# A change to a kernel

A Trainium2 kernel in Tile. Each change is traced through the code before it is run; then its result is given, and at the end why.

## The inputs

From the reference program:

~~~python
D_MODEL = 1024
BATCH = 1
SEQ = 256
DEPTH = 2
HEAD_DIM = 64
N_Q_HEADS = 8
N_KV_HEADS = 2
Q_PER_KV = N_Q_HEADS // N_KV_HEADS
ATTN_WIDTH = N_Q_HEADS * HEAD_DIM
KV_WIDTH = N_KV_HEADS * HEAD_DIM
N_BRANCH = 3
SSM_WIDTH = D_MODEL - ATTN_WIDTH
SSM_GROUP = 16
N_SSM_GROUPS = SSM_WIDTH // SSM_GROUP
SSM_STATE = 64
MIX_WIDTH = ATTN_WIDTH + SSM_WIDTH
PROJ_WIDTH = ATTN_WIDTH + 6 * KV_WIDTH + N_BRANCH * N_Q_HEADS + SSM_WIDTH
CMP_LEN = 32
CMP_STRIDE = 16
SLC_LEN = 64
N_SEL = 16
WINDOW = 512
Q_BLOCK = 128
DT_MIN = 1e-3
DT_MAX = 1e-1
D_FF = 2816
N_EXPERTS = 8
TOP_K = 2
N_DENSE = (DEPTH + 1) // 2
N_MOE = DEPTH // 2
DEEPNORM_ALPHA = (2.0 * DEPTH) ** 0.25
DEEPNORM_BETA = (8.0 * DEPTH) ** -0.25
LN_EPS = 1e-5
RMS_EPS = 1e-6
kernel_name = 'hybrid_nsa_s5_moe_deepnorm_block'
~~~

The reference program's inputs, by name, type and shape:

~~~text
x: float32 [1, 256, 1024]
c: float32 [1, 1024]
w_in: float32 [2, 1024, 1816]
cmp_pos_k: float32 [2, 32, 64]
cmp_pos_v: float32 [2, 32, 64]
cmp_w1_k: float32 [2, 32, 64, 64]
cmp_w2_k: float32 [2, 64, 64]
cmp_w1_v: float32 [2, 32, 64, 64]
cmp_w2_v: float32 [2, 64, 64]
ssm_a_re: float32 [2, 32, 64]
ssm_a_im: float32 [2, 32, 64]
ssm_log_dt: float32 [2, 32]
ssm_b_re: float32 [2, 32, 64, 16]
ssm_b_im: float32 [2, 32, 64, 16]
ssm_c_re: float32 [2, 32, 16, 64]
ssm_c_im: float32 [2, 32, 16, 64]
ssm_d: float32 [2, 32, 16]
ssm_w_glu: float32 [2, 512, 512]
norm_attn: float32 [2, 512]
norm_ssm: float32 [2, 512]
w_out: float32 [2, 1024, 1024]
ada_w: float32 [2, 1024, 6144]
ada_b: float32 [2, 6144]
ln_g: float32 [2, 2, 1024]
ln_b: float32 [2, 2, 1024]
ffn_w_gate: float32 [1, 1024, 2816]
ffn_w_up: float32 [1, 1024, 2816]
ffn_w_down: float32 [1, 2816, 1024]
moe_router: float32 [1, 1024, 8]
moe_w_gate: float32 [1, 8, 1024, 2816]
moe_w_up: float32 [1, 8, 1024, 2816]
moe_w_down: float32 [1, 8, 2816, 1024]
~~~

## The kernel

This version passes the check below. Parts that the changes do not touch are left out, as marked.

~~~python
import math
from contextlib import ExitStack
import concourse.bass as bass
import concourse.tile as tile
from concourse import mybir
from concourse.masks import make_identity
F32 = mybir.dt.float32
F32R = mybir.dt.float32r
BF = mybir.dt.bfloat16
I32 = mybir.dt.int32
U32 = mybir.dt.uint32
AF = mybir.ActivationFunctionType
OP = mybir.AluOpType
# ... lines 14 to 16 left out
KT = 8
SEQ = 256
NT = 2
DEPTH = 2
ALPHA = (2.0 * DEPTH) ** 0.25
D_FF = 2816
NB = D_FF // 256
NEXP = 8
LN_EPS = 1e-5
RMS_EPS = 1e-6
NEG = -1.0e30
# ... lines 28 to 37 stand in the diff
TAPS = {}
class Trunk:
    def __init__(self, tc, ctx, io):
        self.tc, self.nc, self.ctx, self.io = tc, tc.nc, ctx, io
        self.cp = ctx.enter_context(tc.tile_pool(name="const", bufs=1))
        self.rawp = ctx.enter_context(tc.tile_pool(name="raw", bufs=4))
        self.act = ctx.enter_context(tc.tile_pool(name="act", bufs=1))
        self.ps = ctx.enter_context(tc.tile_pool(name="ps", bufs=1, space=PSUM))
# ... lines 46 to 49 left out
    def bank(self, tag="B"):
        return self.ps.tile([128, 512], F32, tag=tag, name="bank" + tag, bufs={"A": 2, "B": 3, "C": 2, "D": 1}[tag])
# ... lines 52 to 63 left out
    def split(self, src, dst_view=None, m=512, into=None):
        nc = self.nc
        H, L = into or (self.mx.tile([128, self.wide], F32R, tag=n, name=n, bufs=self.nhl)[:, :m] for n in "HL")
        if dst_view is None and len(src.shape) == 3:
# ... lines 68 to 70 left out
        nc.scalar.activation(Hv, src, AF.Copy)
# ... lines 72 to 78 left out
    def consts(self):
        nc, cp = self.nc, self.cp
        self.ident = cp.tile([128, 128], F32, name="ident")
        make_identity(nc, self.ident)
        self.identb = cp.tile([128, 128], BF, name="identb")
        nc.vector.tensor_copy(self.identb, self.ident)
        self.ones = cp.tile([128, 128], F32, name="ones")
        nc.vector.memset(self.ones, 1.0)
        self.mhalf = cp.tile([128, 1], F32, name="mhalf")
        nc.vector.memset(self.mhalf, -0.5)
        stage = self.mx.tile([128, 8, 128], F32, tag="qT", name="stage", bufs=1)
        self.stage = stage
        zz = stage[:, 6, :]
        nc.vector.memset(zz, 0.0)
# ... lines 93 to 99 stand in the diff
        for tt in range(NT):
            nc.gpsimd.affine_select(out=self.kmask[:, tt, :], in_=zz[:, 0:16], compare_op=OP.is_ge,
                                    fill=NEG, base=128 * tt - 31, pattern=[[-16, 16]],
                                    channel_multiplier=1)
        self.bm = cp.tile([128, 8], F32, name="bm")
        nc.vector.tensor_reduce(self.bm, self.ident.rearrange("p (h n) -> p h n", h=8),
                                axis=AX.X, op=OP.add)
    def params(self):
        nc, cp, io = self.nc, self.cp, self.io
        self.mod = [cp.tile([128, 48], F32, name=f"mod{l}") for l in range(DEPTH)]
# ... lines 110 to 114 left out
        first = self.ada_unit(0, 0, 0)
        ldt = cp.tile([16, 2, 2], F32, name="ldt")
# ... lines 117 to 121 left out
        self.early = [first, self.ada_unit(0, 0, 1)]
# ... lines 123 to 132 left out
        self.mod = [cp.tile([128, 48], F32, name=f"mod{l}") for l in range(DEPTH)]
        pt = self.bank("C")
        nc.tensor.transpose(pt[:, :8], stc, self.ident[:8, :8])
        cc = cp.tile([128, 8], F32, name="cc")
        nc.vector.tensor_copy(cc, pt[:, :8])
# ... lines 138 to 144 stand in the diff
        nc.tensor.transpose(pt[:, :96], stb, self.ident[:96, :96])
        self.adab = cp.tile([128, 96], F32, name="adab")
        nc.vector.tensor_copy(self.adab, pt[:, :96])
        v = self.adab.rearrange("p (l a s k) -> p l a s k", l=2, a=2, s=3)
        for l in range(DEPTH):
            nc.vector.tensor_scalar(v[:, l, :, 1:3, :], v[:, l, :, 1:3, :], 1.0, None, op0=OP.add)
        yield
        self.par = cp.tile([128, 3, DEPTH, 16], F32, name="par")
        for l in range(DEPTH):
            nc.vector.tensor_copy(stg[0:16, l].rearrange("q (e p) -> q e p", e=2),
                                  ldt[:, l].unsqueeze(2).to_broadcast([16, 2, 64]))
            pt = self.bank("C")
# ... lines 157 to 163 left out
        for l in range(DEPTH):
            pt = self.bank("C")
            nc.tensor.transpose(pt[:, :92], stg[:92, l], self.ident[:92, :92])
            pc = cp.tile([128, 44], F32, name=f"pcol{l}")
            nc.vector.tensor_copy(pc, pt[:, 48:92])
            nc.vector.tensor_scalar(pc[:, 36:40], pc[:, 36:40], 0.25, None, op0=OP.mult)
            self.pcol.append(pc)
        pt = self.bank("C")
        nc.tensor.transpose(pt[:, :64], stn, self.ident[:64, :64])
        self.lnc = cp.tile([128, 2, 4, 8], F32, name="lnc")
# ... lines 174 to 178 left out
    def ada(self, l, ds, early=()):
        nc = self.nc
        pt = self.bank("D")
        for k in range(KT):
            t = early[k] if k < len(early) else self.ada_unit(l, ds, k)
            for q in range(4):
                nc.tensor.matmul(pt[32 * q:32 * q + 32, :], self.cpad[:, k, :], t[:, 512 * q:512 * q + 512],
                                 start=(k == 0), stop=(k == KT - 1))
            yield
        sb = self.mx.tile([128, 512], F32, tag="asb", name="asb", bufs=1)
        nc.scalar.activation(sb, pt, AF.Copy)
# ... lines 190 to 196 left out
    def ada_v(self, l, units):
        nc = self.nc
        for u in units:
            t = self.raw().rearrange("p (k n) -> p k n", k=KT)
            nc.sync.dma_start(t, self.io["ada_w"][l][:, 256 * u:256 * u + 256].rearrange("(k p) n -> p k n", p=128))
            acc = self.mx.tile([128, 256], F32, tag="asb", name="acc", bufs=1)
            for k in range(KT):
                c = self.cpad[:, k, 0:1]
                if k == 0:
                    nc.vector.tensor_scalar(acc, t[:, k], c, None, op0=OP.mult)
                else:
                    nc.vector.scalar_tensor_tensor(acc, t[:, k], c, acc, op0=OP.mult, op1=OP.add)
            pt = self.bank("D")
            for i in range(2):
                nc.tensor.matmul(pt[:, i:i + 1], acc[:, 128 * i:128 * i + 128], self.ones[:, 0:1], start=True, stop=True)
            c = slice(2 * u, 2 * u + 2)
            nc.vector.tensor_add(self.mod[l][:, c], pt[:, 0:2], self.adab[:, 48 * l + 2 * u:48 * l + 2 * u + 2])
            yield
    def gate_row(self, l, i, g=None):
        nc = self.nc
        g = self.act.tile([128, D], F32, tag="grow", name="grow") if g is None else g
        for hf in range(2):
            pt = self.bank("D")
            for q in range(4):
                col = 24 * i + 16 + 4 * hf + q
# ... lines 222 to 224 left out
            nc.scalar.activation(g[:, 512 * hf:512 * hf + 512], pt, AF.Copy)
        return g
    def ab_cols(self, l, i):
# ... lines 228 to 233 left out
        A = self.act.tile([128, 8], F32, tag="colA", name="colA", bufs=2)
        B = self.act.tile([128, 8], F32, tag="colB", name="colB", bufs=2)
        nc.vector.tensor_mul(A, self.lnc[:, 0, n, :], sc)
        nc.vector.tensor_mul(B, self.lnc[:, 1, n, :], sc)
        nc.vector.tensor_add(B, B, sh)
        return A, B
    def modulate(self, z, A, B, keep=None):
        nc = self.nc
        if keep is None:
            HL = self.act.tile([128, 2, KT, SEQ], F32R, tag="hHL", name="hHL")
            H, L = HL[:, 0], HL[:, 1]
        for k2 in range(KT // 2):
# ... lines 246 to 250 left out
            if keep is None:
                h = self.t2([128, 2, SEQ])
            else:
                h = keep[:, 2 * k2:2 * k2 + 2, :]
            for a in range(2):
                k = 2 * k2 + a
                src = pt[:, 256 * a:256 * a + 256]
                if a == 0:
                    nc.scalar.activation(h[:, a, :], src, AF.Identity, bias=B[:, k:k + 1], scale=A[:, k:k + 1])
                else:
                    nc.vector.tensor_scalar(h[:, a, :], src, A[:, k:k + 1], B[:, k:k + 1], op0=OP.mult, op1=OP.add)
            if keep is None:
                Hv = H[:, 2 * k2:2 * k2 + 2, :]
                nc.scalar.activation(Hv, h, AF.Copy)
                nc.vector.tensor_sub(L[:, 2 * k2:2 * k2 + 2, :], h, Hv.bitcast(F32))
        return None if keep is not None else (H, L)
    def ln_rows(self, l, i, t=None):
        nc = self.nc
        t = self.raw() if t is None else t
# ... lines 270 to 273 left out
    def residual_norm(self, x, banks, grow, tt):
        nc = self.nc
        st = self.act.tile([128, 2, 6], F32, tag="st", name="st", bufs=2)
        for hf in range(2):
            xs = x[:, tt, 512 * hf:512 * hf + 512]
            t = self.t2([128, 512])
            nc.vector.tensor_mul(t, banks[hf], grow[:, 512 * hf:512 * hf + 512])
            nc.vector.scalar_tensor_tensor(xs, xs, ALPHA, t, op0=OP.mult, op1=OP.add)
            nc.vector.bn_stats(st[:, hf, :], xs)
        self.normalize(x[:, tt, :], st)
    def moments(self, st):
        nc = self.nc
        mv = self.act.tile([128, 2], F32, tag="mv", name="mv", bufs=2)
        nc.vector.bn_aggr(mv, st)
# ... lines 288 to 292 left out
    def normalize(self, xs, st):
        mean, rs = self.moments(st)
# ... lines 295 to 297 left out
        for tt in range(NT):
            nc.gpsimd.tensor_mul(x[:, tt, :], x[:, tt, :], g)
            nc.gpsimd.tensor_add(x[:, tt, :], x[:, tt, :], b)
    def open_mix(self, mx):
        nc = self.nc
        self.mx = mx
# ... lines 304 to 314 left out
        self.kz = mx.tile([128, 2, 2, SEQ], F32, name="kz")
    def clear_mix(self):
        for t in (self.CAr, self.CAi, self.Tp):
            t = t.rearrange("p q d x -> p q (d x)") if len(t.shape) == 4 else t
            self.nc.scalar.activation(t, self.ones[:, 0:1].unsqueeze(2).to_broadcast(list(t.shape)), AF.Copy, scale=0.0)
        for t in (self.Dk, self.kcz, self.kcs, self.kz):
            self.nc.gpsimd.memset(t, 0.0)
    def t2(self, shape, dt=F32):
        return self.mx.tile(shape, dt, tag="t2", name="t2", bufs=self.nt2)
    def e2(self, shape, dt=F32):
        return self.mx.tile(shape, dt, tag="e2", name="e2", bufs=2)
# ... lines 326 to 339 left out
    def ssm_small(self):
        nc, cp = self.nc, self.cp
        v = nc.vector
        tmp = [self.mx.tile([128, 224], F32, tag="t2", name="t2", bufs=5) for _ in range(5)]
        ld, ar, ai = (self.par[:, m].rearrange("p l q -> p (l q)") for m in range(3))
        self.pw = self.mx.tile([128, 2, 5, 32], F32, name="pw")
# ... lines 346 to 380 left out
        pr = [self.pw[:, 0, d, :] for d in range(5)]
        pi = [self.pw[:, 1, d, :] for d in range(5)]
# ... lines 383 to 393 left out
        v.tensor_scalar(self.npwi, self.pw[:, 1], -1.0, None, op0=OP.mult)
# ... lines 395 to 423 left out
        return self.mx.tile(shape, F32, tag="sl", name="sl", bufs=3)
    def ssm_load(self, l, dma, dma_c):
# ... lines 426 to 428 left out
        for ri, n in enumerate(("ssm_b_re", "ssm_b_im")):
            dma(b[:, ri], io[n][l].rearrange("(q e) p h -> (e p) q h", e=2))
        for ri, n in enumerate(("ssm_c_re", "ssm_c_im")):
            dma_c(c[:, ri], io[n][l].rearrange("(b g) h p -> (g h) b p", b=4))
        return b, c
    def ssm_tables(self, l, b, c, tag):
# ... lines 435 to 437 left out
        pt = self.bank(tag)
# ... lines 439 to 446 left out
        nc.scalar.activation(ct.rearrange("p r q x -> p (r q x)"), pt, AF.Copy)
        CAr, CAi = self.CAr, self.CAi
        for e in range(2):
            pp = slice(64 * e, 64 * e + 64)
            cc = slice(16 * e, 16 * e + 16)
# ... lines 452 to 456 left out
        for gi in range(4):
            yield
            sl = slice(4 * gi, 4 * gi + 4)
            ls = slice(16 * l + 4 * gi, 16 * l + 4 * gi + 4)
            def wide(ap, axis):
                return ap.unsqueeze(axis).to_broadcast([128, 4, 4, 16])
            def prods(e, xr, ar, xi, ai):
                t = [self.mx.tile([128, 4, 4, 16], F32, tag="%s%d" % ("vg"[e is g], i), name="tp", bufs=1)
# ... lines 465 to 491 left out
            for a in range(2):
                pw = self.bank(tag)
# ... lines 494 to 511 left out
        for hf, e in enumerate((self.nc.gpsimd, self.nc.vector)):
# ... lines 513 to 551 left out
    def ssm_scan(self, l, uT):
        nc, mx = self.nc, self.mx
        v, g = nc.vector, nc.gpsimd
        mm = nc.tensor.matmul
        U = mx.tile([128, 16, 64], F32, tag="U", name="U", bufs=1)
# ... lines 557 to 681 left out
        self.nc.scalar.activation(H, src, AF.Identity, scale=col)
        self.nc.vector.scalar_tensor_tensor(L, src, col, H.bitcast(F32), op0=OP.mult, op1=OP.subtract)
# ... lines 684 to 695 left out
    def compress(self, l, kvb, w1r, w2, hd):
        nc, mx = self.nc, self.mx
# ... lines 698 to 700 left out
        nc.scalar.activation(kcs[:, :, 0:256], kvb.rearrange("p (x t) -> p x t", x=2), AF.Copy)
# ... lines 702 to 741 left out
    def cmp_probs(self, qT, gates):
        nc, mx = self.nc, self.mx
        v = nc.vector
        pt = self.bank("A")
        for j in range(4):
            nc.tensor.matmul(pt[32 * j:32 * j + 32, :256], self.kcz, qT[:, j, :], start=True, stop=True)
        st = mx.tile([128, SEQ], F32, tag="cs", name="cst", bufs=2)
        v.tensor_copy(st, pt[:, :256])
        pt = self.bank("A")
        for tt in range(NT):
            nc.tensor.transpose(pt[:, 128 * tt:128 * tt + 128], st[:, 128 * tt:128 * tt + 128], self.ident)
# ... lines 753 to 765 left out
        for tt in range(NT):
# ... lines 767 to 769 left out
        pt = self.bank("A")
        for tt in range(NT):
            nc.tensor.transpose(pt[:, 128 * tt:128 * tt + 128], s[:, tt].rearrange("p h n -> p (h n)"), self.ident)
        pc = mx.tile([128, SEQ], F32, tag="cs", name="pcT", bufs=2)
        nc.scalar.activation(pc, pt[:, :256], AF.Copy)
        return pc
    def attention(self, l, qT, vs, gates, pc, vb, oH, oL):
        nc, mx = self.nc, self.mx
# ... lines 778 to 780 left out
        for tt in range(NT):
            nk = 128 * (tt + 1)
            ts = slice(128 * tt, 128 * tt + 128)
            O = self.bank("A").rearrange("p (j q) -> p j q", j=4)
            for kv in range(2):
# ... lines 786 to 789 left out
                for j in range(4):
                    sp = self.bank().rearrange("p (b n) -> p b n", b=2)[:, :, :nk]
                    mm(sp, qT[:, j, ts], self.kz[:, kv, :, :nk], start=True, stop=False)
                    mm(sp[:, :, nk - 128:], self.identb, self.cmask, start=False, stop=True)
# ... lines 794 to 805 left out
                for b in range(2):
                    for kt in range(tt + 1):
# ... lines 808 to 814 left out
                        else:
                            nc.scalar.activation(ptS, pt, AF.Copy)
                        mm(ov.rearrange("p j q -> p (j q)"), vs[:, kt, b, 64 * kv:64 * kv + 64], ptS,
                           start=(b == 0 and kt == 0), stop=False)
                for j in range(4):
                    mm(ov[:, j, :], vb[:, 2 * j + kv, :], pc[:, ts], start=False, stop=(j == 3))
            sq = self.t2([128, 4, 128])
# ... lines 822 to 824 left out
            rs.append(self.rms_scale(ss[:, 0:1]))
            for j in range(4):
                self.scaled_split(oH[:, j, ts], oL[:, j, ts], O[:, j, :], self.pcol[l][:, 32 + j:33 + j])
        return rs
    def mixer(self, l, x, after=None):
        nc, mx, io = self.nc, self.mx, self.io
        v = nc.vector
        w_in = io["w_in"][l].rearrange("(k p) n -> p k n", p=128)
        A, B = self.ab_cols(l, 0)
        hH, hL = self.modulate(x, A, B)
# ... lines 835 to 839 left out
        done = [0]
        def ada(n):
            while done[0] < n:
                next(todo)
                done[0] += 1
            if n == 16:
                next(todo, None)
# ... lines 847 to 850 left out
        uT = mx.tile([128, 4, SEQ], F32, tag="uT", name="uT", bufs=1)
        for i in range(2):
            t = unit(1304 + 256 * i)
            pt = self.proj_T(t, hH, hL)
            nc.scalar.activation(uT[:, 2 * i:2 * i + 2, :].rearrange("p a t -> p (a t)"), pt, AF.Copy)
# ... lines 856 to 862 left out
        for xi, n in enumerate(("cmp_w1_k", "cmp_w1_v")):
# ... lines 864 to 875 left out
        nc.scalar.activation(self.kz[0:64, 0], kb[0:64], AF.Copy)
# ... lines 877 to 882 left out
        vbk = [self.bank() for _ in range(NT)]
        for k2 in range(4):
            H, L = self.split(t[:, 2 * k2:2 * k2 + 2, :])
            for a in range(2):
                k = 2 * k2 + a
                for tt in range(NT):
                    ts = slice(128 * tt, 128 * tt + 128)
                    self.mm3(vbk[tt][:, :256], hH[:, k, ts], hL[:, k, ts], H[:, 256 * a:256 * a + 256],
                             L[:, 256 * a:256 * a + 256], k == 0, k == KT - 1)
        for tt in range(NT):
            nc.scalar.activation(vs[:, tt].rearrange("p b d -> p (b d)"), vbk[tt][:, :256], AF.Copy)
        t = mx.tile([128, KT, 24], F32, tag="wg", name="wg", bufs=1)
        nc.gpsimd.dma_start(t, w_in[:, :, 1280:1304])
        H, L = self.split(t, lambda z: z.rearrange("p (k n) -> p k n", k=KT), KT * 24)
        gp = self.bank()
        for k in range(KT):
            self.mm3(gp[:24, :256], H[:, 24 * k:24 * k + 24], L[:, 24 * k:24 * k + 24], hH[:, k, :], hL[:, k, :],
                     k == 0, k == KT - 1)
        gT = mx.tile([24, SEQ], F32, tag="gT", name="gT", bufs=1)
        v.tensor_copy(gT, gp[:24, :256])
        gp = self.bank()
        for tt in range(NT):
# ... lines 905 to 910 left out
        qT = mx.tile([128, 4, SEQ], F32, tag="qT", name="qT", bufs=1)
        wq = w_in[:, :, 0:512].rearrange("p k (e j d) -> p k e (j d)", e=2, j=4)
        for i in range(2):
# ... lines 914 to 917 left out
            nc.scalar.activation(qT[:, 2 * i:2 * i + 2, :].rearrange("p a t -> p (a t)"), pt, AF.Copy, scale=0.125)
        ada(11)
        wgl = self.load_kn(io["ssm_w_glu"][l], 4, 512)
        oHL = self.act.tile([128, 2, KT, SEQ], F32R, tag="hHL", name="oHL")
# ... lines 922 to 930 left out
        for hf in range(2):
            c = slice(512 * hf, 512 * hf + 512)
            t = self.raw().rearrange("p (k n) -> p k n", k=4)
            nc.sync.dma_start(t, w[512:1024, c].rearrange("(k p) n -> p k n", p=128))
            bk = self.out_proj(t, oH[:, 4:8], oL[:, 4:8], "C")
            for tt in range(NT):
                y = self.t2([128, 512])
# ... lines 938 to 940 left out
        st = [self.act.tile([128, 2, 6], F32, tag="st", name="st", bufs=2) for _ in range(NT)]
        for hf in range(2):
            c = slice(512 * hf, 512 * hf + 512)
# ... lines 944 to 946 left out
            bk = self.out_proj(t, oH[:, 0:4], oL[:, 0:4], "AC"[hf], hf == 1)
            for tt in range(NT):
                y = self.t2([128, 512])
                v.scalar_tensor_tensor(y, bk[tt], rs_a[tt], grow[:, c], op0=OP.mult, op1=OP.mult)
                v.tensor_add(x[:, tt, c], x[:, tt, c], y)
                v.bn_stats(st[tt][:, hf, :], x[:, tt, c])
        for tt in range(NT):
            self.normalize(x[:, tt, :], st[tt])
    def out_proj(self, t, oH, oL, tag, last=False):
        bk = [self.bank(tag) for _ in range(NT)]
        order = [(k, tt) for k in range(4) for tt in range(NT)]
        if last:
            order.sort(key=lambda z: z[1])
        hl = {}
        for k, tt in order:
            if k not in hl:
                hl[k] = self.split(t[:, k, :])
            ts = slice(128 * tt, 128 * tt + 128)
            self.mm3(bk[tt], oH[:, k, ts], oL[:, k, ts], *hl[k], k == 0, k == 3)
        return bk
    def ffn(self, l, x, fillers, after):
        nc, io = self.nc, self.io
        A, B = self.ab_cols(l, 1)
        hH, hL = self.modulate(x, A, B)
        after()
        wg, wu, wd = (io[n][l // 2] for n in ("ffn_w_gate", "ffn_w_up", "ffn_w_down"))
        bk = [[self.bank("A") for _ in range(2)], [self.bank("C") for _ in range(2)]]
        def up(b):
            out = []
            for w in (wg, wu):
                t = self.raw().rearrange("p (k n) -> p k n", k=8)
                nc.sync.dma_start(t, w[:, 256 * b:256 * b + 256].rearrange("(k p) n -> p k n", p=128))
                out.append(self.proj_T(t, hH, hL))
            s = self.t2([128, 512])
            nc.scalar.activation(s, out[0], AF.Silu)
            nc.vector.tensor_mul(s, s, out[1])
            aa = self.mx.tile([128, 2, 2, SEQ], F32R, tag="uT" if b % 2 else "U", name="aHL", bufs=1)
            aH, aL = aa[:, 0], aa[:, 1]
            nc.scalar.activation(aH.rearrange("p a t -> p (a t)"), s, AF.Copy)
            nc.vector.tensor_sub(aL.rearrange("p a t -> p (a t)"), s, aH.bitcast(F32).rearrange("p a t -> p (a t)"))
            return aH, aL
        def down(b, a_):
            aH, aL = a_
            t = self.raw().rearrange("p (k n) -> p k n", k=2)
            nc.sync.dma_start(t, wd[256 * b:256 * b + 256, :].rearrange("(k p) n -> p k n", p=128))
            order = [(i, tt, hf) for i in range(2) for tt in range(NT) for hf in range(2)]
            if b == NB - 1:
                order.sort(key=lambda z: (z[1], z[2], z[0]))
            hl = {}
            for i, tt, hf in order:
                if (i, hf) not in hl:
                    hl[i, hf] = self.split(t[:, i, 512 * hf:512 * hf + 512])
                ts = slice(128 * tt, 128 * tt + 128)
                self.mm3(bk[tt][hf], aH[:, i, ts], aL[:, i, ts], *hl[i, hf],
                         b == 0 and i == 0, b == NB - 1 and i == 1)
        prev = None
        for b in range(NB):
            cur = up(b)
            if prev is not None:
                down(b - 1, prev)
            prev = cur
            fillers(b)
        down(NB - 1, prev)
        return bk
    def open_moe(self, mo):
        self.mx = mo
        self.nt2 = 2
        self.wide, self.nhl = 1024, NHL
        self.unit = 0
# ... lines 1016 to 1024 stand in the diff
        nc.gpsimd.iota(self.iota, pattern=[[1, 256]], base=0, channel_multiplier=0,
                       allow_small_or_imprecise_dtypes=True)
        self.onesb = cp.tile([128, 128], BF, name="onesb")
        nc.vector.memset(self.onesb, 1.0)
        self.tri = cp.tile([128, 128], BF, name="tri")
        nc.gpsimd.affine_select(out=self.tri, in_=self.onesb, compare_op=OP.is_gt, fill=0.0,
                                base=0, pattern=[[1, 128]], channel_multiplier=-1)
        self.rw = cp.tile([128, KT, 8], F32, name="rw")
        nc.gpsimd.dma_start(self.rw, self.io["moe_router"][0].rearrange("(k p) e -> p k e", p=128))
        self.half2 = cp.tile([128, 64], F32, name="half2")
# ... lines 1035 to 1041 stand in the diff
        v = nc.vector
        def small(shape, name, dt=F32):
            return mx.tile(shape, dt, tag=name, name=name, bufs=1)
        A, B = self.ab_cols(l, 1)
        h = mx.tile([128, KT, SEQ], F32, tag="xH", name="h32", bufs=1)
        self.modulate(x, A, B, keep=h)
        pt = self.bank()
        for k in range(KT):
            for tt in range(NT):
                nc.tensor.matmul(pt[:, 8 * tt:8 * tt + 8], h[:, k, 128 * tt:128 * tt + 128], self.rw[:, k, :],
                                 start=(k == 0 and tt == 0), stop=(k == KT - 1 and tt == NT - 1))
# ... lines 1053 to 1059 left out
        for tt in range(NT):
# ... lines 1061 to 1067 left out
        M = small([128, NT, 8], "M", BF)
        v.tensor_add(M, eq[:, 0], eq[:, 1])
        pt = self.bank()
        for tt in range(NT):
            nc.tensor.matmul(pt[:, 16:24], self.onesb, M[:, tt, :], start=(tt == 0), stop=(tt == 1))
        for tt in range(NT):
# ... lines 1074 to 1095 left out
        v.tensor_tensor(ok, sk.unsqueeze(1).to_broadcast([128, npl, 8]), self.caps, op=OP.is_le)
        fit = small([128, npl], "fit")
        v.tensor_reduce(fit, ok, axis=AX.X, op=OP.min)
        plan = small([128, 1], "plan")
        v.memset(plan, float(npl))
        for i in range(npl - 1, -1, -1):
            d = small([128, 1], "pland")
            v.tensor_scalar(d, plan, -1.0, float(i), op0=OP.mult, op1=OP.add)
            v.scalar_tensor_tensor(plan, d, fit[:, i:i + 1], plan, op0=OP.mult, op1=OP.add)
        self.plan = small([128, 1], "plani", U32)
        v.tensor_copy(self.plan, plan)
# ... lines 1107 to 1133 left out
    def moe_up_unit(self, w, b):
        t = self.moe_raw().rearrange("p (k n) -> p k n", k=8)
        self.nc.sync.dma_start(t, w[:, :, 256 * b:256 * b + 256].rearrange("o (k p) n -> p (o k) n", p=128))
        return t
    def moe_down_unit(self, w, b):
        t = self.moe_raw().rearrange("p (k n) -> p k n", k=2)
        self.nc.sync.dma_start(t, w[:, 256 * b:256 * b + 256, :].rearrange("o (k p) n -> p (o k) n", p=128))
        return t
    def weights(self, e):
        return [self.io[n][0, bass.ds(e, 1)] for n in ("moe_w_gate", "moe_w_up", "moe_w_down")]
    def prefetch(self, n):
        wg, wu, _ = self.weights(0)
        for i in range(len(self.ready), len(self.ready) + n):
            self.ready["gu"[i % 2], i // 2] = self.moe_up_unit((wg, wu)[i % 2], i // 2)
    def gather(self, wanted, xH, xL, out, pos=None):
        nc, mx = self.nc, self.mx
# ... lines 1150 to 1152 left out
        tiles = []
        for place, o, w, ch in wanted:
            col = [self.pos[:, tt, place:place + 1] if pos is None else pos[tt] for tt in range(NT)]
            for tt in range(NT):
                self.sel = v.tensor_scalar(sel[:, tt, n:n + w], self.iota[:, o:o + w], col[tt], None, op0=OP.is_equal)
            tiles.append((n, w, ch))
# ... lines 1159 to 1163 left out
        for k2 in range(KT // 2):
# ... lines 1165 to 1174 left out
            h = self.t2([128, 2, 256])
            for a in range(2):
                k = 2 * k2 + a
                src = pt[:, 256 * a:256 * a + n]
                A, B = self.mA[:, k:k + 1], self.mB[:, k:k + 1]
                if a and pos is not None:
                    v.tensor_scalar(h[:, a, 0:n], src, A, B, op0=OP.mult, op1=OP.add)
                else:
                    nc.scalar.activation(h[:, a, 0:n], src, AF.Identity, bias=B, scale=A)
            ks = slice(2 * k2, 2 * k2 + 2)
            for s, w, ch in tiles:
                c = self.chunks[ch[0]]
                Hv = c[:, ks, 0:w]
                Lv = self.chunks[ch[1]][:, ks, :] if w == 128 else c[:, ks, 64:128]
                nc.scalar.activation(Hv, h[:, :, s:s + w], AF.Copy)
                v.tensor_sub(Lv, h[:, :, s:s + w], Hv.bitcast(F32))
        yield
        for s, w, ch in tiles:
            pt = self.bank()
            for tt in range(NT):
# ... lines 1195 to 1201 stand in the diff
        n = self.wide // 256
        if pre:
# ... lines 1204 to 1212 stand in the diff
                k = n * i0 + a
                c = slice(256 * a, 256 * a + 256)
                for (w, ch, _), g in zip(tiles, gu):
                    for i in range(2):
                        o = g[:, 256 * i:256 * i + 256]
                        st, sp = k == 0 and i == 0, k == KT - 1 and i == 1
                        x1 = self.chunks[ch[0]][:, k, :]
                        mm(o, x1, hl[i][0][:, c], start=st, stop=False)
                        mm(o, x1, hl[i][1][:, c], start=False, stop=sp and w == 64)
                    if w == 128:
                        for i in range(2):
                            mm(g[:, 256 * i:256 * i + 256], self.chunks[ch[1]][:, k, :], hl[i][0][:, c],
                               start=False, stop=k == KT - 1 and i == 1)
        return gu
    def glu(self, tiles, gu, ab):
        nc = self.nc
        v = nc.vector
        for n, ((w, _, _), g) in enumerate(zip(tiles, gu)):
            if w == 128:
                t = ab[n][:, 0:256]
                nc.scalar.activation(t, g[:, 0:256], AF.Silu)
                v.tensor_mul(t, t, g[:, 256:512])
            else:
                t = ab[n][:, 0:128]
                gs = self.t2([128, 512])
                nc.scalar.activation(gs, g, AF.Copy)
                pt = self.bank("D")
                for i in range(4):
                    nc.tensor.matmul(pt[:, 64 * i:64 * i + 64], gs[:, 128 * i:128 * i + 128], self.half2,
                                     start=(i == 0), stop=(i == 3))
                nc.scalar.activation(t, pt[:, 0:128], AF.Silu)
                v.tensor_mul(t, t, pt[:, 128:256])
    def turn(self, tiles, ab):
# ... lines 1246 to 1252 stand in the diff
                    nc.tensor.transpose(pt[:, 128 * i:128 * i + 128], ab[n][:, 128 * i:128 * i + 128], self.ident)
                src = pt[:, :256].rearrange("p (i n) -> p i n", i=2)
# ... lines 1255 to 1261 stand in the diff
        return out
    def down(self, tiles, aa, t, Y, first, last):
        mm = self.nc.tensor.matmul
        for i in range(2):
            if self.wide == 1024:
                H, L = self.split(t[:, i, :], m=D)
            for hf in range(2):
                if self.wide == 1024:
                    wH, wL = H[:, 512 * hf:512 * hf + 512], L[:, 512 * hf:512 * hf + 512]
                else:
                    wH, wL = self.split(t[:, i, 512 * hf:512 * hf + 512])
                st, sp = first and i == 0, last and i == 1
                for (w, _, _), a, y in zip(tiles, aa, Y):
                    a1 = a[:, i, 0:128]
                    mm(y[hf], a1, wH, start=st, stop=False)
                    mm(y[hf], a1, wL, start=False, stop=sp and w == 64)
                    if w == 128:
                        mm(y[hf], a[:, i, 128:256], wH, start=False, stop=sp)
    def scatter(self, place, tiles, Y, acc, first, end=None):
# ... lines 1281 to 1314 stand in the diff
                batches.append([])
            batches[-1] += cut(place, cap)
        batches = [b for b in batches if b]
        tiles = {p0: list(got)}
        waiting = []
        def start(force=False):
            if waiting or not batches:
                return
            need = sum(w // 64 for _, _, w in batches[0])
            if need > len(free):
                assert not force
                return
            batch = [(p, o, w, [free.pop(0) for _ in range(w // 64)]) for p, o, w in batches.pop(0)]
            out = []
            waiting.append((self.gather(batch, xH, xL, out), batch, out))
        def step(whole=False):
            while waiting:
                it, batch, out = waiting[0]
                if next(it, 0) == 0:
                    waiting.pop()
                    for (p, _, _, _), t in zip(batch, out):
# ... lines 1336 to 1406 stand in the diff
        g, bb = self.ln_rows(l, 0, self.moe_raw())
        xg = self.moe_raw().rearrange("p (t d) -> p t d", t=NT)
        self.ready = {}
        self.prefetch(len(self.ring) - 2)
        for tt, e in enumerate((v, p)):
# ... lines 1412 to 1414 left out
        next(route)
# ... lines 1416 to 1418 left out
        for tt, e in enumerate((v, p)):
            nc.scalar.activation(xH[:, tt], xg[:, tt], AF.Copy)
            e.tensor_sub(xL[:, tt], xg[:, tt], xH[:, tt].bitcast(F32))
        self.prefetch(2)
        got = []
        first = self.gather([(7, 0, 128, (0, 1))], xH, xL, got, [self.pos_e[:, tt, 0:1] for tt in range(NT)])
        next(first)
        next(route)
# ... lines 1427 to 1437 stand in the diff
        def settle():
            for tt in range(NT):
                v.tensor_mul(acc[:, tt], acc[:, tt], gr)
                for z in (xH, xL):
                    v.scalar_tensor_tensor(acc[:, tt], z[:, tt].bitcast(F32), ALPHA, acc[:, tt], op0=OP.mult, op1=OP.add)
        unit = self.unit
        for a in tc.Switch(plan, len(PLANS)):
            self.unit = unit
            self.experts(PLANS[a], who, xH, xL, got, acc, pre, lambda: self.gate_row(l, 1, gr), settle, (gr, st))
            g, bb = self.ln_rows(l, 1, self.moe_raw())
        self.tap("acc", acc)
        for tt in range(NT):
            mean, rs = self.moments(st[tt])
            for hf in range(2):
                c = slice(512 * hf, 512 * hf + 512)
# ... lines 1453 to 1456 left out
    def run(self, out):
        nc, tc, io = self.nc, self.tc, self.io
        v = nc.vector
        with tc.tile_pool(name="mix", bufs=1) as mx:
# ... lines 1461 to 1463 left out
            next(params)
            x = self.act.tile([128, NT, D], F32, tag="x", name="x")
            for i, _ in enumerate(self.ada(0, 0, self.early)):
                if i == 2:
                    nc.sync.dma_start(x, io["x"][0].rearrange("(a p) d -> p a d", p=128))
            next(params)
            self.ssm_small()
            def tables():
                self.clear_mix()
                for _ in self.ssm_tables(0, *self.bc, "C"):
                    pass
                for _ in params:
# ... lines 1476 to 1487 left out
            def fill(bk):
                if 2 <= bk < 10:
                    next(ada1, None)
                if bk == NB - 2:
                    grow.append(self.gate_row(0, 1))
                if bk == 0:
                    self.bc = self.ssm_load(1, nc.sync.dma_start, nc.sync.dma_start)
                if bk >= 0:
                    next(tables1, None)
            y = self.ffn(0, x, fill, lambda: self.gain_bias(x, g, bb))
            gr = grow[0]
            g, bb = self.ln_rows(0, 1)
            for tt in range(NT):
                self.residual_norm(x, y[tt], gr, tt)
# ... lines 1502 to 1504 left out
        with tc.tile_pool(name="moe", bufs=1) as mo:
            self.open_moe(mo)
            self.moe(1, x, out)
def body(tc, *args):
    io = dict(zip(_INS, args))
# ... lines 1510 to 1516 left out
def kernel(**inputs):
# ... lines 1518 to 1524 left out
    for name in _INS:
        a = _np.ascontiguousarray(inputs[name])
        arrays[f"in_{name}_dram"] = a
        args.append(nc.dram_tensor(f"in_{name}_dram", a.shape, _mybir.dt.from_np(a.dtype), kind="ExternalInput").ap())
    for i, (shape, dtype) in enumerate(_OUTS):
        dt = _mybir.dt.from_np(_np.dtype(dtype))
        args.append(nc.dram_tensor(f"out_{i}_dram", shape, dt, kind="ExternalOutput").ap())
# ... lines 1532 to 1535 left out
~~~

## The check

Each version is built for the chip and then run in the instruction-level simulator with its race detector on. The run must end, and the outputs must be finite and agree with the reference within bounds. A version can fail by a data race, a semaphore race, a deadlock, NaN or inf, wrong values, a read of memory that it has not written, or a refusal by the build. The simulator fills memory that was never written with NaN and refuses most reads of bytes that still belong to an earlier tile. Tile gives a tile its slot at its first write; tiles of one tag take their slots in the order in which the code first writes them, while other ready work may be reordered; a deadlock over slots is found when the kernel is built. The race detector takes semaphore waits and drains, with what follows from them, as order. Queue order serves between TensorE's matmuls and transposes, except in the row-tile case below; on another engine it does not order a compute instruction's write after an earlier compute instruction's read, whatever the distance. It also counts as data races, when nothing orders them, two engines on one PSUM bank and 32-partition quadrant, reads included; two matmuls from different row tiles of one tiling mode into one bank and quadrant; and two Pool instructions in which different Q7 cores both read or both write the same 16 partitions, the cores being counted from each operand's start partition. A wait on an engine's compute instruction covers its earlier compute instructions. Most reads of SBUF or PSUM bytes last written under another tensor's name are refused, padding included.

## Change 1, to the kernel above

~~~diff
--- before.py
+++ after.py
@@ -28,10 +28,14 @@
 GELU_C = math.sqrt(2.0 / math.pi)
 MAGIC = 12582912.0
 PLANS = [
-    [(7, 128), (6, 64), (0, 192), (5, 64), (1, 192), (4, 64), (2, 128), (3, 64)],
-    [(7, 128), (0, 128), (1, 128), (2, 128), (3, 128), (4, 128), (5, 128), (6, 128)],
-    [(7, 256), (6, 64), (0, 192), (5, 64), (1, 128), (4, 64), (2, 64), (3, 64)],
-    [(7, 256), (0, 256), (1, 256), (2, 192), (3, 128), (4, 128), (5, 128), (6, 128)],
+    [([(7, 128)], []), ([(6, 64)], [7]), ([(0, 192), (5, 64)], [6]), ([(4, 64)], [0, 5]),
+     ([(1, 192), (3, 64)], [4]), ([(2, 128)], [1, 3]), ([], [2])],
+    [([(7, 128)], []), ([(0, 128)], [7]), ([(1, 128)], [0]), ([(2, 128)], [1]), ([(3, 128)], [2]),
+     ([(4, 128)], [3]), ([(5, 128)], [4]), ([(6, 128)], [5]), ([], [6])],
+    [([(7, 256)], [7]), ([(6, 64)], []), ([(0, 192), (5, 64)], [6]), ([(4, 64)], [0, 5]),
+     ([(1, 128), (3, 64)], [4]), ([(2, 64)], [1, 3]), ([], [2])],
+    [([(7, 256)], [7]), ([(0, 256)], [0]), ([(1, 256)], [1]), ([(2, 192)], []), ([(3, 128)], [2]),
+     ([(4, 128)], [3]), ([(5, 128)], [4]), ([(6, 128)], [5]), ([], [6])],
 ]
 RING = 3
 NHL = 5
@@ -93,7 +97,7 @@
         cm = stage[:, 7, :]
         nc.gpsimd.affine_select(out=cm, in_=zz, compare_op=OP.is_ge, fill=NEG,
                                 base=0, pattern=[[-1, 128]], channel_multiplier=1)
-        self.cmask = cp.tile([128, 2, 128], BF, name="cmask")
+        self.cmask = self.mx.tile([128, 2, 128], BF, name="cmask")
         for i in range(2):
             nc.vector.tensor_copy(self.cmask[:, i, :], cm)
         self.kmask = cp.tile([128, NT, 16], F32, name="kmask")
@@ -138,7 +142,7 @@
         th = cp.tile([128, 8], F32, name="cth")
         nc.scalar.activation(th, cc, AF.Tanh, scale=0.5)
         nc.vector.tensor_scalar(th, th, 0.5, 0.5, op0=OP.mult, op1=OP.add)
-        self.cpad = cp.tile([128, 8, 32], F32, name="cpad")
+        self.cpad = self.mx.tile([128, 8, 32], F32, name="cpad")
         nc.vector.memset(self.cpad, 0.0)
         nc.vector.tensor_mul(self.cpad[:, :, 0], cc, th)
         pt = self.bank("C")
@@ -1016,9 +1020,9 @@
         self.ring = [self.raw() for _ in range(4)]
         self.ring += [mo.tile([128, 2048], F32, name="ring%d" % i) for i in range(RING)]
         c = self.act.tile([128, 4, KT, 128], F32R, tag="hHL", name="xg")
-        d = mo.tile([128, 3, KT, 128], F32R, name="xg2")
-        self.chunks = [c[:, i] for i in range(4)] + [d[:, i] for i in range(3)]
-        self.abuf = [mo.tile([128, 384], F32, name="ab%d" % i) for i in range(NB)]
+        d = mo.tile([128, 2, KT, 128], F32R, name="xg2")
+        self.chunks = [c[:, i] for i in range(4)] + [d[:, i] for i in range(2)]
+        self.abuf = [mo.tile([128, 512], F32, name="ab%d" % i) for i in range(NB)]
     def moe_consts(self):
         nc, cp = self.nc, self.cp
         self.iota = cp.tile([128, 256], F32, name="iota")
@@ -1035,7 +1039,7 @@
         nc.vector.tensor_add(self.half2, self.ident[:, 0:64], self.ident[:, 64:128])
         self.caps = cp.tile([128, len(PLANS) - 1, 8], F32, name="caps")
         for i, plan in enumerate(PLANS[:-1]):
-            for place, cap in plan:
+            for place, cap in (item for ups, _ in plan for item in ups):
                 nc.vector.memset(self.caps[:, i, place:place + 1], 8.0 * cap + 7.5)
     def route(self, x, l):
         nc, mx = self.nc, self.mx
@@ -1195,7 +1199,7 @@
                 for r in range(128 // w):
                     nc.tensor.matmul(pt[w * r:w * r + w, 128 * tt:128 * tt + 128],
                                      sel[:, tt, s:s + w].bitcast(F32), self.ident, start=True, stop=True)
-            t = mx.tile([128, SEQ], F32R, tag="selT", name="selT", bufs=7)
+            t = mx.tile([128, SEQ], F32R, tag="selT", name="selT", bufs=8)
             nc.scalar.activation(t, pt[:, :256], AF.Copy)
             out.append((w, ch, t))
     def up_split(self, r, pre=None):
@@ -1204,9 +1208,9 @@
             yield pre
         for k0 in range(n if pre else 0, KT, n):
             yield [self.split(t[:, k0:k0 + n, :], m=self.wide) for t in r]
-    def up(self, tiles, r):
+    def up(self, tiles, r, tag="B"):
         mm = self.nc.tensor.matmul
-        gu = [self.bank() for _ in tiles]
+        gu = [self.bank(tag) for _ in tiles]
         n = self.wide // 256
         for i0, hl in enumerate(r):
             for a in range(n):
@@ -1246,7 +1250,8 @@
         nc = self.nc
         out = []
         for n, (w, _, _) in enumerate(tiles):
-            aa = self.mx.tile([128, 2, 256], F32R, tag="eHL", name="eHL", bufs=3)
+            tag = "eHL" if w == 128 else "eHLs"
+            aa = self.mx.tile([128, 2, 2 * w], F32R, tag=tag, name=tag, bufs=3 if w == 128 else 4)
             if w == 128:
                 pt = self.bank("D")
                 for i in range(2):
@@ -1255,7 +1260,7 @@
                 av = aa.rearrange("p i (r n) -> p r i n", r=2)
             else:
                 src = ab[n][:, 0:128].rearrange("p (i n) -> p i n", i=2)
-                av = aa[:, :, 0:128].rearrange("p i (r n) -> p r i n", r=2)
+                av = aa.rearrange("p i (r n) -> p r i n", r=2)
             nc.scalar.activation(av[:, 0], src, AF.Copy)
             nc.vector.tensor_sub(av[:, 1], src, av[:, 0].bitcast(F32))
             out.append(aa)
@@ -1281,34 +1286,39 @@
         nc, mx = self.nc, self.mx
         v = nc.vector
         last = len(tiles) - 1
-        for hf in range(2):
-            c = slice(512 * hf, 512 * hf + 512)
-            pts = [self.bank() for _ in range(NT)]
+        for qr in range(4):
+            c = slice(256 * qr, 256 * qr + 256)
+            pt = self.bank()
             for n, ((w, _, sT), y) in enumerate(zip(tiles, Y)):
-                yy = mx.tile([128, 2, 512], F32R, tag="yy", name="yy", bufs=1)
-                nc.scalar.activation(yy[:, 0], y[hf], AF.Copy)
-                v.tensor_sub(yy[:, 1], y[hf], yy[:, 0].bitcast(F32))
+                yq = y[qr // 2][:, 256 * (qr % 2):256 * (qr % 2) + 256]
+                yy = mx.tile([128, 2, 256], F32R, tag="yy", name="yy", bufs=2)
+                nc.scalar.activation(yy[:, 0], yq, AF.Copy)
+                v.tensor_sub(yy[:, 1], yq, yy[:, 0].bitcast(F32))
                 for tt in range(NT):
                     for i in range(2):
-                        nc.tensor.matmul(pts[tt], sT[:, 128 * tt:128 * tt + 128], yy[:, i],
-                                         start=(n == 0 and i == 0), stop=(n == last and i == 1))
+                        nc.tensor.matmul(pt[:, 256 * tt:256 * tt + 256], sT[:, 128 * tt:128 * tt + 128], yy[:, i],
+                                         start=(n == 0 and i == 0 and tt == 0),
+                                         stop=(n == last and i == 1 and tt == NT - 1))
             for tt in range(NT):
                 gc = self.gate[:, tt, place:place + 1]
+                z, a = pt[:, 256 * tt:256 * tt + 256], acc[:, tt, c]
                 if end is not None:
                     gr, st = end
-                    t = self.t2([128, 512])
-                    v.scalar_tensor_tensor(t, pts[tt], gc, gr[:, c], op0=OP.mult, op1=OP.mult)
-                    v.tensor_add(acc[:, tt, c], acc[:, tt, c], t)
-                    v.bn_stats(st[tt][:, hf, :], acc[:, tt, c])
+                    t = self.t2([128, 512])[:, 0:256]
+                    v.scalar_tensor_tensor(t, z, gc, gr[:, c], op0=OP.mult, op1=OP.mult)
+                    v.tensor_add(a, a, t)
+                    v.bn_stats(st[tt][:, qr, :], a)
                 elif first:
-                    v.tensor_scalar(acc[:, tt, c], pts[tt], gc, None, op0=OP.mult)
+                    v.tensor_scalar(a, z, gc, None, op0=OP.mult)
                 else:
-                    v.scalar_tensor_tensor(acc[:, tt, c], pts[tt], gc, acc[:, tt, c], op0=OP.mult, op1=OP.add)
+                    v.scalar_tensor_tensor(a, z, gc, a, op0=OP.mult, op1=OP.add)
     def experts(self, plan, who, xH, xL, got, acc, pre, aside, settle, end):
         def cut(place, cap):
             return [(place, o, 128 if cap - o >= 128 else 64) for o in range(0, cap, 128)]
         free = [i for i in range(len(self.chunks)) if i not in got[0][1]]
-        (p0, cap0), rest = plan[0], plan[1:]
+        items = [item for ups, _ in plan for item in ups]
+        caps = dict(items)
+        (p0, cap0), rest = items[0], items[1:]
         batches = [[p for p in cut(p0, cap0)[1:]]]
         for place, cap in rest:
             if sum(w for _, _, w in batches[-1]) + cap > 256:
@@ -1336,71 +1346,74 @@
                         tiles.setdefault(p, []).append(t)
                 if not whole:
                     return
-        def complete(i):
-            while len(tiles.get(plan[i][0], [])) < len(cut(*plan[i])):
+        def complete(place):
+            while len(tiles.get(place, [])) < len(cut(place, caps[place])):
                 start(True)
                 step(True)
-        def banks(ts):
-            return [[self.bank("AC"[n]) for _ in range(2)] for n in range(len(ts))]
-        def up(b, w, ts, ready):
-            r = [ready[k, b] if (k, b) in ready else self.moe_up_unit(ww, b) for k, ww in zip("gu", w)]
-            return lambda: self.up(ts, self.up_split(r, pre if ready and b == 0 and plan[0][1] == 128 else None))
-        def both(cur, prev, ready, first, end=None):
-            if prev is not None:
-                pplace, ptiles, pw = prev
-                Y = banks(ptiles)
+        where = {}
+        def room(place, downs):
+            n = sum(2 * w for _, _, w in cut(place, caps[place]))
+            held = [(a, a + m) for q, (a, m) in where.items() if q not in downs]
+            a = next(a for a in range(0, 513 - n, 128) if all(a + n <= lo or a >= hi for lo, hi in held))
+            where[place] = (a, n)
+        def parts(place, b):
+            a, out = where[place][0], []
+            for w, _, _ in tiles[place]:
+                out.append(self.abuf[b][:, a:a + 2 * w])
+                a += 2 * w
+            return out
+        def turned(places, b):
+            return {q: self.turn(tiles[q], old[q][b]) for q in places}
+        done = 0
+        old = {}
+        for i, (ups, downs) in enumerate(plan):
+            if not ups:
+                settle()
+            for place, _ in ups:
+                complete(place)
+            start()
+            ups = [place for place, _ in ups]
+            before = [q for q in downs if q not in ups]
+            for place in ups:
+                room(place, before)
+                old[place] = [parts(place, b) for b in range(NB)]
+            for q in before:
+                del where[q]
+            w = {q: self.weights(who[q]) for q in ups + before}
+            tags = iter("ACB")
+            Y = {q: [[self.bank(tag) for _ in range(2)] for _, tag in zip(tiles[q], tags)] for q in downs}
+            free_tags = list(tags)
+            nxt = {}
             for b in range(NB):
-                if cur is not None:
-                    _, ctiles, w = cur
-                    upb = up(b, w, ctiles, ready)
-                if prev is not None:
-                    d = self.moe_down_unit(pw[2], b)
-                    aa = self.turn(ptiles, [self.abuf[b][:, 256 * n:] for n in range(len(ptiles))])
-                if cur is not None:
-                    gu = upb()
-                if prev is not None:
-                    self.down(ptiles, aa, d, Y, b == 0, b == NB - 1)
-                if cur is not None:
-                    self.glu(ctiles, gu, [self.abuf[b][:, 256 * n:] for n in range(len(ctiles))])
+                cur = turned(before, 0) if b == 0 else nxt
+                nxt = {}
+                for n, q in enumerate(ups):
+                    r = [self.ready[k, b] if i == 0 and (k, b) in self.ready else self.moe_up_unit(ww, b)
+                         for k, ww in zip("gu", w[q])]
+                    gu = self.up(tiles[q], self.up_split(r, pre if i == 0 and b == 0 and caps[q] == 128 else None),
+                                 "C" if n and "C" in free_tags else "B")
+                    self.glu(tiles[q], gu, old[q][b])
+                    if n == 0 and b < NB - 1:
+                        nxt = turned(before, b + 1)
+                for q in downs:
+                    d = self.moe_down_unit(w[q][2], b)
+                    aa = cur[q] if q in cur else self.turn(tiles[q], old[q][b])
+                    self.down(tiles[q], aa, d, Y[q], b == 0, b == NB - 1)
+                if not ups and b < NB - 1:
+                    nxt = turned(before, b + 1)
                 if b:
                     step()
-            if prev is not None:
-                self.scatter(pplace, ptiles, Y, acc, first, end)
-        def alone(cur, ready, first):
-            place, ctiles, w = cur
-            Y = banks(ctiles)
-            for b in range(NB):
-                upb = up(b, w, ctiles, ready)
-                ab = [self.abuf[(b + n) % NB] for n in range(len(ctiles))]
-                self.glu(ctiles, upb(), ab)
-                d = self.moe_down_unit(w[2], b)
-                self.down(ctiles, self.turn(ctiles, ab), d, Y, b == 0, b == NB - 1)
-            self.scatter(place, ctiles, Y, acc, first)
-        prev = None
-        done = 0
-        for i, (place, cap) in enumerate(plan):
-            complete(i)
-            start()
-            cur = (place, tiles[place], self.weights(who[place]))
-            ready = self.ready if i == 0 else {}
-            if cap > 192:
-                if prev is not None:
-                    both(None, prev, {}, done == 0)
-                    done += 1
-                alone(cur, ready, done == 0)
+            for n, q in enumerate(reversed(downs)):
+                self.scatter(q, tiles[q], Y[q], acc, done == 0, None if ups else end)
                 done += 1
-                prev = None
-            else:
-                both(cur, prev, ready, done == 0)
-                done += prev is not None
-                prev = cur
             step(True)
-            for _, ch, _ in cur[1]:
-                free.extend(ch)
+            for q in ups:
+                for _, ch, _ in tiles[q]:
+                    free.extend(ch)
+                if q in downs:
+                    del where[q]
             if i == 2:
                 aside()
-        settle()
-        both(None, prev, {}, False, end)
     def moe(self, l, x, out):
         nc, mx, tc = self.nc, self.mx, self.tc
         v, p = nc.vector, nc.gpsimd
@@ -1427,11 +1440,11 @@
         for _ in first:
             pass
         with tc.issue_after(self.routed.ins):
-            c = [t.rearrange("p k n -> p (k n)") for t in self.chunks[3:7]]
+            c = [t.rearrange("p k n -> p (k n)") for t in self.chunks[2:6]]
             pre = [self.split(self.ready[k, 0][:, 0:4, :], into=c[2 * i:2 * i + 2]) for i, k in enumerate("gu")]
         acc = x
         gr = self.act.tile([128, D], F32, tag="grow", name="grow")
-        st = [self.act.tile([128, 2, 6], F32, tag="st", name="st", bufs=2) for _ in range(NT)]
+        st = [self.act.tile([128, 4, 6], F32, tag="st4", name="st4", bufs=2) for _ in range(NT)]
         plan = nc.values_load(self.plan[0:1, 0:1], min_val=0, max_val=len(PLANS) - 1)
         who = [nc.values_load(self.order[0:1, r:r + 1], engines=[mybir.EngineType.SP], min_val=0, max_val=7)
                for r in range(7)] + [0]
~~~

### Trace

1. Hunks in order.
 - `PLANS`: each entry becomes (ups, downs).
 - `cmask`, `cpad`: moved from the `const` pool to `self.mx` (512 B and 1024 B).
 - `open_moe`: `xg2` has 2 chunks, so `self.chunks` has 6; the 11 `abuf` tiles are 512 wide.
 - `caps` loop: flattened over ups.
 - `selT`: bufs 7 to 8.
 - `up`: takes a PSUM tag.
 - `turn`: `eHL` (3) for w=128, new `eHLs` (4) for w=64.
 - `scatter`: four quarters, both token halves in one B bank, `yy` bufs 2, stats in `qr`.
 - `experts`: rewritten around `room`, `parts`, `turned`, with Y tags "ACB".
 - `moe`: `pre` in chunks 2 to 5; `st4` is [128,4,6].

2. Capacities. Plan 0 keeps 7:128, 6:64, 0:192, 5:64, 1:192, 4:64, 2:128, 3:64. Plans 1 to 3 also keep their old numbers per place, so `self.caps` holds the same values. Downs of plans 0 and 2 are 7,6,0,5,4,1,3,2; of plans 1 and 3, 7,0,1,2,3,4,5,6. Each place is projected up once and down once.

3. Do the Switch cases still end on one ring slot, since `g, bb` outlive the Switch? Each case calls `moe_raw` 8·22 − 7 + 8·11 = 257 times before `ln_rows`. The count is plan independent, so the question closes.

4. `cmask` and `cpad`. `consts` already takes `stage` from `self.mx`, so the pool exists then. Printed readers are `attention` for `cmask` and `ada`, `ada_v` for `cpad`. The printed `ada1` calls come from `fill`, inside `with tc.tile_pool(name="mix"...)`. Lines 1502 to 1504 are left out; no printed line of the MoE phase names either tile.

5. Chunks, plan 0. `got` holds (0,1); free is [2,3,4,5]. Batches in item order 7,6,0,5,4,1,3,2 are [6,0a,0b] (4 chunks), [5,4] (2), [1a,1b,3] (4), [2] (2).
 - i=0: the first batch takes 2,3,4,5; then 0,1 are freed.
 - i=1: [5,4] takes 0,1; then 2 is freed.
 - i=2: 1 is free, 4 needed, so no start; at the end 5 are free.
 - i=3: [1a,1b,3] takes 4; with place 4's chunk, 2 are free.
 - i=4: [2] takes 2.
 Every `complete` finds its tiles.

6. Does that first batch overwrite `pre` (chunks 2 to 5)? `self.gather(...)` is a generator; its first `next` comes from `step()` under `if b:`, after `up` at b=0 has read `pre`. In plans 2 and 3 `complete(7)` gathers into chunks 2 and 3 first, but `caps[q] == 128` is false there and `pre` is unused. Closed.

7. Chunks, other plans. Plan 1: [0,1],[2,3],[4,5],[6] start at i=0,2,4,5 with 4,4,4,2 free. Plan 2: [7b,6] needs 3 of 4; [0a,0b,5] at i=1 needs 4 of 5; [4,1,3] is forced at i=3 with 6 free; then [2] takes 1. Plan 3: [7b], [0a,0b], [1a,1b], [2a,2b], [3,4] are forced with 4,6,6,6,6 free; [5,6] starts at i=5 with 4. `assert not force` never fires.

8. `room`. Plan 0: 7 at [0,256); 6 at [0,128), overlapping 7; 0 at [0,384) and 5 at 384, the last value of `range(0, 385, 128)`; 4 at 0; 1 at 0 and 3 at 384; 2 at 0. Does an overlap destroy unread data? `cur = turned(before, 0)` reads `abuf[0]` before `glu` writes it, and `nxt = turned(before, b + 1)` reads `abuf[b+1]` during trip b, before the next trip's `glu`. In trip 10 no `nxt` is made and `cur` holds `abuf[10]`. A second up place writes `abuf[b]`, already turned too. A 256 place is in both ups and downs, gets all 512 columns with nothing held, and is deleted from `where` at the end. Closed.

9. `eHL` slots. The worst trip has downs [0,5] or [1,3]: `cur` and `nxt` hold 2 `eHL` of 3 and 4 `eHLs` of 4. `turned(b+2)` follows `down(b)` in the code, so those slots are released first. With 256, two `eHL` per trip are consumed in that trip. For w=64 the tile is [128,2,128], which `a[:, i, 0:128]` fits.

10. PSUM. `zip(tiles[q], tags)` exhausts the tile list first, so no tag is lost. Downs [0,5] take A, C and two B; the single up tile 4 takes the third B. That `gu` is read by `glu` before `step()` writes a gather bank. Ups [0,5] beside down [6]: Y in A, two `gu` in B, one in C. `reversed(downs)` scatters 5 first, whose Y holds two B, with `pt` in the third. A gather holding a B bank over a yield at i=3 would need a fourth. The visible yield after the k2 loop holds none; lines 1165 to 1174 are left out, so no finding rests there.

11. `selT`. In plan 0, six are written by the end of i=1; at i=3 live ones are 0a,0b,5,4,1a,1b,3 = 7 of 8. Plan 2 at i=3 holds 0a,0b,5,4,1,3,2 = 7 of 8. No wait cycle.

12. `scatter` accumulation. Only the matmul with n=0, i=0, tt=0 has start. The Trainium skill's PSUM page says that such a matmul clears the bits of the whole 2 KiB bank in the quadrants written, here all four. The first tt=1 write then overwrites and later ones add. No second start falls in the bank while it is open. Reads of `z` follow both halves.

13. ACT may read quarter 1 of a Y bank while VectorE reads quarter 0, which the PSUM page names as a collision even read against read. Both are accesses of one tile in one bank, and Tile orders two engines on the same bank of one tensor. VectorE alone reads `pt`. `yy` is a rotated tile with tracked releases. Closed.

14. Residual and statistics. `settle()` runs on the entry with empty ups, after `aside()` at i=2 has written `gr`. That entry has one down in every plan, so `end` covers each of 4 quarters × 2 halves once and fills `st4` wholly. The quarters have equal counts of 256. `first` is true for one scatter only, and it writes all of `acc`. `bn_aggr(mv, st)` gets four groups instead of two.

15. Space. MoE pool: abuf +5632, xg2 −4096, selT +1024, eHLs +4096, yy 0, giving +6656 B. Const is −1536 B, act +192 B, net +5312 B in the MoE phase; in the mix phase +192 B. The total cannot be formed, because pool lines are left out.

16. Weighing. Nothing printed fails. The riskiest new access is the overlapping `abuf` range, closed by `nxt = turned(before, b + 1)`. The residue is unseen space and B-bank pressure at i=3 of plan 0. The forecast is a pass.

Verdict before the run: it passes the check (chance of passing: 80 in 100).

### Result

The version passed the check.

## Why change 1 passed

A near version deadlocked:

~~~text
DeadlockException: Deadlock detected!
Tile bankB_12056 (needed by I-12065, InstMatmult from kernel.py::1224) is waiting for a slot of tag 'B' of pool 'ps' (bufs=3); all of that tag's slots are held by bankB_11116, bankB_11117, bankB_12047.
Tile selT_12052 (needed by I-12053, InstActivation from kernel.py::1203) is waiting for a slot of tag 'selT' (without tag= or offset=, a tile's tag is its name) of pool 'moe' (bufs=7); all of that tag's slots are held by selT_12038, selT_12045, selT_6921, selT_7572, selT_7579, selT_8550, selT_8557.
[cut]
~~~

From that version to this one:

~~~diff
--- before.py
+++ after.py
@@ -98,5 +98,5 @@
         nc.gpsimd.affine_select(out=cm, in_=zz, compare_op=OP.is_ge, fill=NEG,
                                 base=0, pattern=[[-1, 128]], channel_multiplier=1)
-        self.cmask = cp.tile([128, 2, 128], BF, name="cmask")
+        self.cmask = self.mx.tile([128, 2, 128], BF, name="cmask")
         for i in range(2):
             nc.vector.tensor_copy(self.cmask[:, i, :], cm)
@@ -143,5 +143,5 @@
         nc.scalar.activation(th, cc, AF.Tanh, scale=0.5)
         nc.vector.tensor_scalar(th, th, 0.5, 0.5, op0=OP.mult, op1=OP.add)
-        self.cpad = cp.tile([128, 8, 32], F32, name="cpad")
+        self.cpad = self.mx.tile([128, 8, 32], F32, name="cpad")
         nc.vector.memset(self.cpad, 0.0)
         nc.vector.tensor_mul(self.cpad[:, :, 0], cc, th)
@@ -1200,5 +1200,5 @@
                     nc.tensor.matmul(pt[w * r:w * r + w, 128 * tt:128 * tt + 128],
                                      sel[:, tt, s:s + w].bitcast(F32), self.ident, start=True, stop=True)
-            t = mx.tile([128, SEQ], F32R, tag="selT", name="selT", bufs=7)
+            t = mx.tile([128, SEQ], F32R, tag="selT", name="selT", bufs=8)
             nc.scalar.activation(t, pt[:, :256], AF.Copy)
             out.append((w, ch, t))
~~~

The tightest place is `selT`. Before the Switch, `got` already holds place 7's tile, and every case uses it again through `tiles = {p0: list(got)}`. Its slot therefore stays taken through case 0, although that case scatters place 7 at i=1. This follows from the code and from the message, which still lists `selT_6921`.

In plan 0 at i=3, the tiles of 0 (two), 5 and 4 are live, and the batch [1a,1b,3] is gathered before 0 and 5 are scattered. With `got` that makes 1+2+1+1+2+1 = 8, exactly `bufs=8`.

With `bufs=7` the message lists seven holders. By order and id spacing they are likely `got`, 0a and 0b, 5 and 4, 1a and 1b. `selT_12052`, likely place 3's, waits. A slot comes back only after a scatter of 0 or 5, and those follow the remaining trips of `up`.

That `up` needs `bankB_12056`, but two B banks are likely place 5's Y. The third, `bankB_12047`, is likely the gather's `pt`, which the blocked `nc.scalar.activation(t, pt[:, :256], AF.Copy)` must read. The two waits close a cycle.

With the eighth slot that copy runs and the bank comes back. The deciding rule is from the message: a tile waits until a slot of its tag is free.

On a chip. No chip run of this version is shown, and a pass in the simulator leaves that open.

The trace in hindsight. Step 11 bears on the deciding count, and its margin is false. "7 of 8" for plan 0 at i=3 is 8 of 8, since `got`'s tile outlives each case; "7 of 8" for plan 2 is likewise 8: `got`, 0a, 0b, 5, 4, 1, 3, 2. By the trace's own count, seven slots would have been enough, which the near run refutes. Step 10 rightly fixed on B-bank pressure at i=3 of plan 0 but rested on left-out lines and did not tie it to `selT`. The pass settles that doubt, the space total left open in step 15, and the unseen readers of `cmask` and `cpad` in step 4, as far as the simulator goes.

To carry over. When gathers are rescheduled inside a Switch, count slots of each tag with every tile written before the Switch and used in its cases as held throughout, and check which PSUM bank a producer waiting for a slot keeps.
